# A change to a kernel

A Trainium2 kernel in raw Bass. Each change is traced through the code before it is run; then its result is given, and at the end why.

## The inputs

From the reference program:

~~~python
D_MODEL = 1024
BATCH = 1
SEQ = 128
DEPTH = 2
DEC_BATCH = 1
DEC_SEQ = 512
PAST_LEN = 128
GRID_W = 64
N_EVEN = (DEPTH + 1) // 2
N_ODD = DEPTH // 2
EPS = 1e-6
Q_BLOCK = 128
ROPE_BASE = 10000.0
B_HEADS = 8
B_KV_HEADS = 2
B_HEAD_DIM = 64
A_HEADS = 4
A_QK_DIM = 64
A_V_DIM = 128
A_CHUNK = 64
EVEN_IN = B_HEADS * B_HEAD_DIM + 2 * B_KV_HEADS * B_HEAD_DIM + A_HEADS * (2 * A_QK_DIM + 2 * A_V_DIM) + 4 * A_HEADS
EVEN_MIX = B_HEADS * B_HEAD_DIM + A_HEADS * A_V_DIM
C_HEADS = 8
C_Q_LORA = 384
C_KV_LORA = 256
C_NOPE = 64
C_ROPE = 32
C_V = 64
D_RNN = 512
RG_BLOCKS = 8
RG_BW = D_RNN // RG_BLOCKS
RG_C = 8.0
CONV_W = 4
CONV_LEFT = 2
ODD_IN = C_Q_LORA + C_KV_LORA + C_ROPE + 2 * D_RNN
ODD_MIX = C_HEADS * C_V + D_RNN
N_EXPERTS = 16
EXPERT_FF = 512
EC_CAPACITY = 2
kernel_name = 'hybrid_diffusion_prefix_step'
~~~

The reference program's inputs, by name, type and shape:

~~~text
x_prompt: float32 [1, 128, 1024]
x_sample: float32 [1, 512, 1024]
state_mlstm_C: float32 [1, 1, 2, 4, 64, 128]
state_mlstm_n: float32 [1, 1, 2, 4, 64]
state_mlstm_m: float32 [1, 1, 2, 4]
cache_gqa_k: float32 [1, 1, 128, 2, 64]
cache_gqa_v: float32 [1, 1, 128, 2, 64]
cache_mla_ckv: float32 [1, 1, 128, 256]
cache_mla_krope: float32 [1, 1, 128, 32]
state_rglru_h: float32 [1, 1, 2, 512]
c: float32 [1, 1024]
c_ctx: float32 [1024]
norm1_w: float32 [2, 1024]
norm2_w: float32 [2, 1024]
final_norm_w: float32 [1024]
ada_w: float32 [2, 1024, 6144]
ada_b: float32 [2, 6144]
ev_w_in: float32 [1, 1024, 2320]
ev_w_out: float32 [1, 1024, 1024]
gqa_q_norm: float32 [1, 64]
gqa_k_norm: float32 [1, 64]
mlstm_gate_b: float32 [1, 16]
mlstm_norm_w: float32 [1, 512]
od_w_in: float32 [1, 1024, 1696]
od_w_out: float32 [1, 1024, 1024]
mla_q_norm: float32 [1, 384]
mla_kv_norm: float32 [1, 256]
mla_w_uq: float32 [1, 384, 768]
mla_w_ukv: float32 [1, 256, 1024]
rg_conv_w: float32 [1, 4, 512]
rg_conv_b: float32 [1, 512]
rg_wa: float32 [1, 2, 8, 64, 64]
rg_ba: float32 [1, 2, 512]
rg_wx: float32 [1, 2, 8, 64, 64]
rg_bx: float32 [1, 2, 512]
rg_lambda: float32 [1, 2, 512]
router_w: float32 [2, 1024, 16]
exp_w_gate: float32 [2, 16, 1024, 512]
exp_w_up: float32 [2, 16, 1024, 512]
exp_w_down: float32 [2, 16, 512, 1024]
~~~

## The kernel

This version passes the check below. Parts that the changes do not touch are left out, as marked.

~~~python
import itertools
import math
from contextlib import ExitStack
import concourse.bass as bass
from concourse import mybir
F32 = mybir.dt.float32
F32R = mybir.dt.float32r
U32 = mybir.dt.uint32
I32 = mybir.dt.int32
BF16 = mybir.dt.bfloat16
ALU = mybir.AluOpType
ACT = mybir.ActivationFunctionType
# ... lines 13 to 68 left out
def build(nc, A, O):
    ctx = ExitStack()
    with ctx:
# ... lines 72 to 102 left out
        def keep_busy(pe, n, b):
            for _ in range(n):
                pe.matmul(bank(b, P), ident[:, :], ident[:, :], start=True, stop=True)
# ... lines 106 to 200 left out
        def front():
# ... lines 202 to 262 left out
            with nc.Block("front") as block:
                @block.sync
                def _(sp):
# ... lines 266 to 301 left out
                    for p, (c, k) in enumerate(pieces):
# ... lines 303 to 332 left out
                def _(pe):
# ... lines 334 to 378 left out
                    def gate(step):
# ... lines 380 to 392 left out
                        else:
                            pe.wait_ge(s["gE"], 3)
                            for kind, src in enumerate((g_a, g_w1, g_en, g_wk)):
# ... lines 396 to 445 left out
                def _(act):
# ... lines 447 to 452 left out
                    def weights_high(i):
                        raw, high = weights[i][0:2]
# ... lines 455 to 457 left out
                        for k in range(0, KD, 2):
                            act.activation(high[:, k:k + 2, :], raw[:, k:k + 2, :], ACT.Copy).then_inc(s["whigh"], 1)
# ... lines 460 to 537 left out
                def _(dve):
# ... lines 539 to 561 left out
                    def weights_low(i):
                        raw, high, low = weights[i][0:3]
                        for k in range(0, KD, 2):
                            dve.wait_ge(s["whigh"], 4 * i + k // 2 + 1)
                            dve.tensor_tensor(low[:, k:k + 2, :], raw[:, k:k + 2, :], high[:, k:k + 2, :], ALU.subtract).then_inc(s["wlow"], 1)
# ... lines 567 to 737 left out
        def mlstm():
# ... lines 739 to 763 left out
            with nc.Block("mlstm") as block:
                @block.gpsimd
                def _(pool):
                    for n, (d, i) in enumerate(steps):
# ... lines 768 to 788 left out
                def _(pe):
# ... lines 790 to 856 left out
                    for i, t in enumerate(order):
# ... lines 858 to 872 left out
                    for n in range(TILES):
                        if n < 2:
                            keep_busy(pe, (8, 6)[n], 3)
                        turn(n)
                    keep_busy(pe, 7, 7)
                @block.scalar
                def _(act):
# ... lines 880 to 903 left out
                    for n, (d, i) in enumerate(steps):
# ... lines 905 to 921 left out
                    for n, t in enumerate(order):
# ... lines 923 to 1021 left out
        def attention(name, heads, scale, q_of, k_of, v_of, slots, tmp, extra=None, short=0):
# ... lines 1023 to 1050 left out
            with nc.Block(name) as block:
# ... lines 1052 to 1056 left out
                def _(pe):
# ... lines 1058 to 1082 left out
                    for i in range(N + NB - 1):
                        if i < N:
# ... lines 1085 to 1091 left out
                            for a in range(2 if wide[i] else 1):
                                w = slice(a * HALF, (a + 1) * HALF) if wide[i] else slice(0, short + P)
                                for n, k in enumerate(parts):
# ... lines 1095 to 1190 left out
        def out_splits(l, s):
            def scalar_end(act):
                act.wait_ge(s["w"], 16)
                for k in SPLIT_FIRST[l]:
                    act.activation(wv_high[:, k, :], wv[:, k, :], ACT.Copy).then_inc(s["high"], 1)
            def vector_end(dve):
                for n, k in enumerate(SPLIT_FIRST[l]):
                    dve.wait_ge(s["high"], n + 1)
# ... lines 1199 to 1223 left out
        PLACE_OF = {w: m for m, w in enumerate(EXPERT_ORDER)}
# ... lines 1225 to 1230 left out
        wraw = [nc.alloc_sbuf_tensor_at(f"wraw{i}", [P, 4096], F32, offset=place[n] + 4 * at) for i, (n, at) in enumerate(SLOT_AT)]
# ... lines 1232 to 1247 left out
        def out_and_route(l, early, ready, following, x_in, final_w=None):
# ... lines 1249 to 1350 left out
            def tensor_choice(pe, selected):
# ... lines 1352 to 1354 left out
                keep_busy(pe, 2, 5)
# ... lines 1356 to 1362 left out
                keep_busy(pe, 5, 5)
# ... lines 1364 to 1413 left out
            then = experts(l, ready, routed, following, x_in, final_w)
            with nc.Block(f"out_{l}") as block:
# ... lines 1416 to 1447 left out
                def _(pe):
# ... lines 1449 to 1485 left out
                    keep_busy(pe, 6, 7)
# ... lines 1487 to 1505 left out
                    keep_busy(pe, 20, 3)
                    turn(PT)
                    keep_busy(pe, 6, 3)
                    pe.wait_ge(s["top"], 1)
                    for n, a in enumerate((idxf[0:NE, 0:CAPS], vals[0:NE, 0:CAPS])):
# ... lines 1511 to 1517 left out
                def _(dve):
# ... lines 1519 to 1556 left out
                    for n, k in enumerate(split_later):
# ... lines 1558 to 1647 left out
        def final_norm(x_in, final_w):
# ... lines 1649 to 1659 left out
            def tensor_last(pe):
                def add_rows(t):
                    pe.wait_ge(x_in[t], 16)
                    for h, b in enumerate(BANKS[t]):
# ... lines 1664 to 1707 left out
            def sync_last(sp):
# ... lines 1709 to 1713 left out
            return {"tensor_last": tensor_last, "scalar_before": scalar_before, "scalar_last": scalar_last, "vector_low": vector_low, "vector_last": vector_last, "sync_last": sync_last}
        def experts(l, ready, routed, following, x_in, final_w=None):
# ... lines 1716 to 1737 left out
            def sync(sp):
# ... lines 1739 to 1743 left out
                if following:
                    following["sync_first"](sp)
# ... lines 1746 to 1748 left out
                if following:
                    following["sync_last"](sp, s["mm"])
# ... lines 1751 to 1757 left out
                if finishing:
                    finishing["sync_last"](sp)
            def gpsimd(pool):
# ... lines 1761 to 1780 left out
                if following:
                    following["gpsimd_last"](pool)
                pool.wait_ge(s["sc"], 16 * (NE - 1))
            def tensor(pe):
# ... lines 1785 to 1803 left out
                def first_hidden():
                    pe.wait_ge(s["selc"], 1)
                    for k in range(4):
                        mm = pe.transpose(bank(k // 2)[:, k % 2 * P:(k % 2 + 1) * P], picked_s[:, k, :], ident[:, :])
                    mm.then_inc(s["xT"], 2)
                    for m in (0, 1):
                        pe.wait_ge(ready[m], landed(m))
                    pairs = [[wraw[m][:, k * 512:(k + 1) * 512] for m in (0, 1)] for k in range(KD)]
                    for n, k in enumerate((0, 4, 1, 5, 2, 6, 3, 7)):
                        if n < 3:
                            pe.wait_ge(s["xk"], n + 1)
                        elif n == 3:
                            pe.wait_ge(s["xca"], 1)
                        elif n == 4:
                            pe.wait_ge(s["xcd"], 1)
                        if n == 2:
                            routed["tensor_chosen"](pe)
                        if n == 5:
                            routed["tensor_prompts"](pe, s["sel"])
                        if n == 7:
                            pe.wait_ge(s["selc"], 2)
                            for j in range(2):
                                mm = pe.transpose(bank(j)[:, 0:P], picked_p[:, j, :], ident[:, :])
                            mm.then_inc(s["xT"], 2)
                        samples(2, xgT[:, 0, k, :], pairs[k], n == 0, n == KD - 1)
                    pe.wait_ge(s["xca"], 2)
                    pe.wait_ge(s["xcd"], 2)
                    for k in range(KD):
                        if k == 4:
                            pe.wait_ge(s["gat1"], 16)
                            turn_rows(1, slice(0, CAPS))
                        mm = prompts(4, xgT[:, 0, k, :], pairs[k], k == 0, k == KD - 1)
                    mm.then_inc(s["mm"], 2)
                def into_hidden(e, h):
                    gate_at, up_at = PLACE_OF[0, e], PLACE_OF[1, e]
                    if h == 0:
                        pe.wait_ge(s["xca"], e + 2)
                        pe.wait_ge(s["xcd"], e + 2)
                        if e >= 2:
                            pe.wait_ge(s["hid"], e)
                        for m in (gate_at, up_at):
                            pe.wait_ge(ready[m % NSLOT], landed(m))
                    for k in range(4 * h, 4 * h + 4):
                        pair = [wraw[m % NSLOT][:, k * 512:(k + 1) * 512] for m in (gate_at, up_at)]
                        samples(5, xgT[:, e % 2, k, :], pair, k == 0, k == KD - 1)
                        mm = prompts(3, xgT[:, e % 2, k, :], pair, k == 0, k == KD - 1)
                    if h:
                        mm.then_inc(s["mm"], 2)
                def turn_hidden(e):
                    pe.wait_ge(s["hid"], e + 1)
                    if e:
                        pe.wait_ge(s["hc"], e)
                    for f in range(FB):
                        mm = pe.transpose(bank(6)[:, f * CAP:(f + 1) * CAP], hid[0:CAP, f::FB], ident[0:CAP, 0:CAP])
                    mm.then_inc(s["hT"], 1)
                def down(e):
                    m = PLACE_OF[2, e]
                    pe.wait_ge(s["hc"], e + 1)
                    if 0 < e < NE - 1:
                        pe.wait_ge(s["ys"], e)
                    pe.wait_ge(ready[m % NSLOT], landed(m))
                    b, bp = down_banks(e)
                    for f in range(FB):
                        pair = [wraw[m % NSLOT][:, f * D + c * 512:f * D + (c + 1) * 512] for c in range(2)]
                        samples(b, hidT[:, f, :], pair, f == 0, f == FB - 1)
                        mm = prompts(bp, hidT[:, f, :], pair, f == 0, f == FB - 1)
                    mm.then_inc(s["mm"], 1)
                routed["tensor_choice"](pe, s["sel"])
                first_hidden()
                for e in range(1, NE):
                    into_hidden(e, 0)
                    turn_hidden(e - 1)
                    if 1 < e < NE - 1:
                        turn(e + 1)
                    into_hidden(e, 1)
                    if e == 1:
                        turn(2)
                    down(e - 1)
                turn_hidden(NE - 1)
                if following:
                    following["tensor_last"](pe)
                down(NE - 1)
# ... lines 1886 to 1892 stand in the diff
                        for c in conds:
                            lo, hi = ((0, CAPS), (CAPS, CAP))[c]
                            ins = act.activation(xgT[:, e % 2, k, lo:hi], bank(0)[:, k * CAP + lo:k * CAP + hi], ACT.Identity,
                                                 scale=scale_of[:, c, k:k + 1], bias=shift_of[:, c, k:k + 1])
                    ins.then_inc(s["xca"], 1)
                def modulate_picked(k):
                    return act.activation(xgT[:, 0, k, 0:CAPS], bank(0)[:, k % 4 * P + k // 4 * CAPS:k % 4 * P + (k // 4 + 1) * CAPS], ACT.Identity,
                                          scale=scale_of[:, 0, k:k + 1], bias=shift_of[:, 0, k:k + 1])
                def modulate_prompts(k):
                    return act.activation(xgT[:, :, k, CAPS:CAP], bank(0)[:, 16 * k:16 * k + 2 * CAPP].rearrange("p (e n) -> p e n", e=2), ACT.Identity,
                                          scale=scale_of[:, 1, k:k + 1], bias=shift_of[:, 1, k:k + 1])
                def turned_rows(e):
                    act.wait_ge(s["xT"], 2 * e + 3)
                    if e >= 2:
                        act.wait_ge(s["mm"], PLACE_OF[1, e - 2] + 1)
                    modulate(e, (0, 1) if e > 1 else (0,))
                def turned_hidden(e):
                    act.wait_ge(s["hT"], e + 1)
                    if e:
                        act.wait_ge(s["mm"], PLACE_OF[2, e - 1] + 1)
                    act.activation(hidT, bank(6)[:, 0:FB * CAP].rearrange("p (k c) -> p k c", k=FB), ACT.Copy).then_inc(s["hc"], 1)
                def gate_hidden(e):
                    act.wait_ge(s["mm"], PLACE_OF[1, e] + 1)
                    if e:
                        act.wait_ge(s["hid"], e)
                    b, bp = hidden_banks(e)
                    act.activation(sg[S2, 0:FF], psum[0:CAPS, b, :], ACT.Silu).then_inc(s["hs"], 1)
                    for q in range(2):
                        act.activation(sg[quad(2 + q, CAPP), FF:FF + QP], psum[quad(q, CAPP), bp, 0:QP], ACT.Silu).then_inc(s["hs"], 1)
                routed["scalar_prompts"](act)
                act.wait_ge(s["sel"], 1)
                act.activation(picked_s, bank(1).rearrange("p (k d) -> p k d", k=4), ACT.Copy).then_inc(s["selc"], 1)
                act.wait_ge(s["xT"], 2)
                for k in (0, 4, 1):
                    modulate_picked(k).then_inc(s["xk"], 1)
                modulate_picked(5).then_inc(s["xca"], 1)
                act.wait_ge(s["sel"], 2)
                act.activation(picked_p, bank(3)[:, 0:256].rearrange("p (k d) -> p k d", k=2), ACT.Copy).then_inc(s["selc"], 1)
                act.wait_ge(s["xT"], 4)
                for k in (0, 2, 4):
                    modulate_prompts(k)
                modulate_prompts(6).then_inc(s["xca"], 1)
                for e in range(NE):
                    if e:
                        turned_hidden(e - 1)
                    if e + 1 < NE:
                        turned_rows(e + 1)
                    gate_hidden(e)
                turned_hidden(NE - 1)
                if finishing:
                    finishing["scalar_before"](act)
                def result_high(c):
                    part = slice(c * 512, (c + 1) * 512)
                    act.wait_ge(s["last"], 3 * (c + 1))
                    act.activation(y_high[0:CAP, part], y_last[0:CAP, part], ACT.Copy).then_inc(s["lasthigh"], 1)
                if following:
                    following["scalar_last"](act, s["mm"], result_high)
                else:
                    for c in range(2):
                        result_high(c)
                    finishing["scalar_last"](act)
            def vector(dve, own):
                def modulate(e, conds):
                    for k in range(4, KD):
                        for c in conds:
                            lo, hi = ((0, CAPS), (CAPS, CAP))[c]
                            at = (k - 4) * CAP
                            ins = dve.tensor_scalar(xgT[:, e % 2, k, lo:hi], bank(1)[:, at + lo:at + hi], scale_of[:, c, k:k + 1], shift_of[:, c, k:k + 1],
                                                    ALU.mult, ALU.add)
                    ins.then_inc(s["xcd"], 1)
                def modulate_picked(k):
                    return dve.tensor_scalar(xgT[:, 0, k, 0:CAPS], bank(1)[:, (k % 4 - 2) * P + k // 4 * CAPS:(k % 4 - 2) * P + (k // 4 + 1) * CAPS], scale_of[:, 0, k:k + 1], shift_of[:, 0, k:k + 1],
                                             ALU.mult, ALU.add)
                def modulate_prompts(k):
                    return dve.tensor_scalar(xgT[:, :, k, CAPS:CAP], bank(1)[:, 16 * (k - 1):16 * (k - 1) + 2 * CAPP].rearrange("p (e n) -> p e n", e=2),
                                             scale_of[:, 1, k:k + 1], shift_of[:, 1, k:k + 1], ALU.mult, ALU.add)
                def turned_rows(e):
                    dve.wait_ge(s["xT"], 2 * e + 4)
                    if e >= 2:
                        dve.wait_ge(s["mm"], PLACE_OF[1, e - 2] + 1)
                    modulate(e, (0, 1) if e > 1 else (0,))
                def hidden(e):
                    if e:
                        dve.wait_ge(s["hT"], e)
                    dve.wait_ge(s["hs"], 3 * e + 1)
                    b, bp = hidden_banks(e)
                    dve.tensor_tensor(hid[0:CAPS, :], sg[S2, 0:FF], psum[S2, b, :], ALU.mult)
                    dve.wait_ge(s["hs"], 3 * e + 3)
                    for q in range(2):
                        ins = dve.tensor_tensor(hid[CAPS:CAP, q * QP:(q + 1) * QP], sg[quad(2 + q, CAPP), FF:FF + QP], psum[quad(2 + q, CAPP), bp, 0:QP], ALU.mult)
                    ins.then_inc(s["hid"], 1)
                def weigh_sample(e, y, c):
                    rows = slice(c * CAPS, (c + 1) * CAPS)
                    return dve.scalar_tensor_tensor(out=y[0:CAPS, c * 512:(c + 1) * 512], in0=psum[rows, down_banks(e)[0], :], scalar=gd[rows, 0, e:e + 1], in1=g2s[rows, :],
                                                    op0=ALU.mult, op1=ALU.mult)
                def weigh_prompt(e, y, q):
                    rows = quad(q, CAPP)
                    return dve.scalar_tensor_tensor(out=y[CAPS:CAP, q * QP:(q + 1) * QP], in0=psum[rows, down_banks(e)[1], 0:QP],
                                                    scalar=gd[rows, 1, e:e + 1], in1=g2p[rows, :], op0=ALU.mult, op1=ALU.mult)
                def weigh(e):
                    dve.wait_ge(s["mm"], PLACE_OF[2, e] + 1)
                    if e:
                        dve.wait_ge(s["sc"], 16 * e)
                    else:
                        dve.wait_ge(s["g2"], 16 * 6)
                        dve.wait_ge(s["gates"], 6)
                    for c in range(2):
                        weigh_sample(e, ye, c)
                    for q in range(4):
                        ins = weigh_prompt(e, ye, q)
                    ins.then_inc(s["ys"], 1)
                routed["vector_choice"](dve, own)
                dve.wait_ge(s["xT"], 2)
                for k in (2, 6, 3):
                    modulate_picked(k)
                modulate_picked(7).then_inc(s["xcd"], 1)
                routed["vector_chosen"](dve)
                dve.wait_ge(s["xT"], 4)
                for k in (1, 3, 5):
                    modulate_prompts(k)
                modulate_prompts(7).then_inc(s["xcd"], 1)
                for c in range(2):
                    dve.tensor_copy(gd[c * CAPS:(c + 1) * CAPS, 0, :], gate[0:CAPS, :]).then_inc(s["gates"], 1)
                for q in range(4):
                    dve.tensor_copy(gd[quad(q, CAPP), 1, :], gate[CAPS:CAP, :]).then_inc(s["gates"], 1)
                for e in range(NE):
                    if e + 1 < NE:
                        turned_rows(e + 1)
                    hidden(e)
                    if e:
                        weigh(e - 1)
                dve.tensor_copy(idf[0:CAP, :], idx[:, NE - 1:NE]).then_inc(s["idf"], 1)
                if following:
                    following["vector_before"](dve)
                dve.wait_ge(s["ids"], 16)
                dve.wait_ge(s["idf"], 1)
                dve.tensor_scalar(pick_last[0:CAP, :], ids[0:CAP, :], idf[0:CAP, :], None, ALU.is_equal)
                dve.wait_ge(s["mm"], M)
                for c in range(2):
                    for q in (2 * c, 2 * c + 1):
                        weigh_prompt(NE - 1, y_last, q).then_inc(s["last"], 1)
                    weigh_sample(NE - 1, y_last, c).then_inc(s["last"], 1)
                for c in range(2):
                    part = slice(c * 512, (c + 1) * 512)
                    dve.wait_ge(s["lasthigh"], c + 1)
                    if finishing:
                        finishing["vector_low"](dve, c)
                    else:
                        dve.tensor_tensor(y_low[0:CAP, part], y_last[0:CAP, part], y_high[0:CAP, part], ALU.subtract)
                if finishing:
                    finishing["vector_last"](dve)
            return {"sync": sync, "gpsimd": gpsimd, "tensor": tensor, "scalar": scalar, "vector": vector}
        pc = Carve(projf)
        po = pc(TILES, ODD_TOK)
        XL = NT + 7
        XS, XPR = 2, NS + 5
        CW, CP = XPR + NP - XS + 1, XPR - XS
        xp = pc(4, XL)
        xg = pc(4, NT)
        rgbd_at = pc.at
        rgbd = pc(16, P)
        xc = [pc(CW)] + [xp[:, f, 0:CW] for f in range(3)]
        tabs_c, kr_rows = pc(ST, 2, CROPE), pc(CROPE)
        rgbd_low = Carve(proj_r, rgbd_at)(16, P)
        wkv = rgbd.rearrange("p a n -> p (a n)")
        wkn, wvc = (wkv[:, i * 1024:(i + 1) * 1024].rearrange("p (k n) -> p k n", k=2) for i in range(2))
        wuq = Carve(ringf)(3, CH * CQK)
        xmf = xm[:, :, :].rearrange("p a b -> p (a b)")
        modf = modrow[:, :, :].rearrange("p a b -> p (a b)")
        gate_tiles = [(ringf, 8192 + 1280 * n) for n in range(2)] + [(ringf, 2560 + 1280 * n) for n in range(4)] + [(holdf, 0), (xmf, 0)]
        Rt = [x[:, a:a + NT] for x, a in gate_tiles]
        It = [x[:, a + NT:a + 2 * NT] for x, a in gate_tiles]
        th = [holdf[:, 1280:1280 + NT], xmf[:, 1280:1280 + NT]] + [ringf[:, 20736 + NT * n:20736 + NT * (n + 1)] for n in range(6)]
        nq, nkv, tq = ringf[:, 7680:7680 + CQL], modf[:, NT:NT + CKVL], modf[:, 0:NT]
        ck_rows = ringf[:, 12032:12288]
        qT2 = Carve(projf)(CH, NT)
        SLOT_C = [projf[:, 5120 + 2560 * i:7680 + 2560 * i].rearrange("p (j n) -> p j n", j=TILES) for i in range(2)]
        kT2 = Carve(ringf, 10752)(CH, NT + P)
        v2 = [ringf[:, 8192 + 512 * n:8704 + 512 * n] for n in range(TILES)] + [xmf[:, 512:1024]]
        MLA_TOP = 16896
        Qr = Carve(ringf, MLA_TOP)(TILES, CH * CQK)
        xrc = Carve(xr[:, :, :].rearrange("p a b -> p (a b)"))
        cqT, ckvT = xrc(3, NT), xrc(2, NT + P)
        xtc = Carve(xT[:, 0:4, :].rearrange("p a b -> p (a b)"))
        ra, rb = xtc(ST, CH * CROPE), xtc(ST, CH * CROPE)
        ROWS = [("rg_conv_w", 16), ("rg_conv_b", 4), ("rg_ba", 8), ("rg_bx", 8), ("rg_lambda", 8), ("state_rglru_h", 8)]
        NROW = 5 * KD + sum(c for _, c in ROWS)
        row_at = dict(zip([nm for nm, _ in ROWS], itertools.accumulate([5 * KD] + [c for _, c in ROWS])))
        keep = sb("keep", [P, 272])
        prow, par, sp_ = keep[0:NROW, 0:128], keep[:, 128:128 + NROW], keep[:, 224:232]
        e_, z_, z2, p_ = (keep[:, 232 + 8 * i:240 + 8 * i] for i in range(4))
        rgbd_high = [Carve(hold_r, 512 * f)(4, P) for f in range(3)] + [Carve(ring_r, 2048)(4, P)]
        CW2 = CW
        xc_halves = [[ring_r[:, a + CW2 * i:a + CW2 * i + CW] for i in range(2)] for a in (12288, 12288 + 2 * CW2, 12288 + 4 * CW2, 21760)]
        GSPANS = ((0, 3 * P), (3 * P, CW - 3 * P))
        LAT = 416
        PAIRS = tuple((k, k + 2) for k in range(0, KD, 2))
        HALVES = ((0, 5), (5, KD))
        ODD_CUTS = [(ODD_TOK, 512, 4 * 4096, PAIRS, (2 * 4096,)), (0, LAT, 5 * 4096, PAIRS, (3 * 4096,)),
                    (LAT, ODD_TOK - LAT, 0, HALVES, (20480, 23808)), (ODD_TOK + 512, 512, 4 * 4096, PAIRS, (3 * 4096,))]
        def odd_weight(i):
            c, n, raw_at, parts, high_at = ODD_CUTS[i]
            if len(high_at) == 1:
                high = cube(ring_r, high_at[0], n)
                pieces = [high[:, a:b, :] for a, b in parts]
            else:
                pieces = [ring_r[:, at:at + (b - a) * n].rearrange("p (k n) -> p k n", n=n) for (a, b), at in zip(parts, high_at)]
            columns = [x[:, k, :] for x, (a, b) in zip(pieces, parts) for k in range(b - a)]
            return (cube(ringf, raw_at, n), list(zip(parts, pieces)), cube(ring_r, raw_at, n),
                    A["od_w_in"][0, :, c:c + n].rearrange("(k p) n -> p k n", p=P), columns)
        odd_w = [odd_weight(i) for i in range(len(ODD_CUTS))]
        def odd_ahead():
            s = {n: sem("n1a_" + n) for n in ("rows", "turnrows", "par", "own", "whigh", "w0", "w1", "w2")}
            def sync_first(sp):
                for cond in range(2):
                    sp.dma_start(prow[2 * KD * cond:2 * KD * (cond + 1), :], mod_rows[1, cond, 0:2 * D].rearrange("(k p) -> k p", p=P)).then_inc(s["rows"], 16)
                sp.dma_start(prow[4 * KD:5 * KD, :], A["norm1_w"][1].rearrange("(k p) -> k p", p=P)).then_inc(s["rows"], 16)
                for nm, c in ROWS:
                    a = A[nm]
                    names = {3: "a b (f p) -> (a b f) p", 2: "a (f p) -> (a f) p", 4: "a b c (f p) -> (a b c f) p"}[len(a.shape)]
                    sp.dma_start(prow[row_at[nm]:row_at[nm] + c, :], a.rearrange(names, p=P)).then_inc(s["rows"], 16)
            def sync_last(sp, mm):
                for i, used in enumerate((41, 43, 46)):
                    sp.wait_ge(mm, used)
                    sp.dma_start(odd_w[i][0], odd_w[i][3]).then_inc(s[f"w{i}"], 16)
            def tensor_last(pe):
                pe.wait_ge(s["rows"], 16 * 9)
                pe.transpose(bank(7)[:, 0:NROW], prow, ident[0:NROW, 0:NROW]).then_inc(s["turnrows"], 1)
            def scalar_last(act, mm, result_high):
# ... lines 2122 to 2131 stand in the diff
                dve.wait_ge(s["turnrows"], 1)
                dve.tensor_copy(par, bank(7)[:, 0:NROW]).then_inc(s["par"], 1)
                dve.wait_ge(s["par"], 1)
# ... lines 2135 to 2140 stand in the diff
                    dve.tensor_tensor(lo[:, a:b, :], raw[:, a:b, :], high, ALU.subtract)
            def gpsimd_last(pool):
                raw, highs, lo = odd_w[1][0:3]
                for n in (2, 3):
# ... lines 2145 to 2151 stand in the diff
                                             "ssq", "root", "recip", "turned", "tmp", "xhigh", "xlow", "mm", "act", "dve", "own", "aown",
                                             "conv", "chigh", "clow", "ghigh", "glow", "gmm", "sg", "y", "ex", "b", "sqrt", "h", "sum", "gelu", "fin", "cend",
                                             "sq", "root2", "norm", "t", "tc", "qmm", "qc", "q2", "kvmm", "mc", "qt", "qtc", "krd", "out", "outh")}
            ssq, rstd = small[:, 0:TILES], small[:, 8:8 + TILES]
            ssq2, rs2 = small[:, 16:26], small[:, 32:42]
            cend = small[:, 184:192]
            diag = small[:, 320:576].rearrange("p (a c) -> p a c", a=2)
            krot = small[:, 320:320 + 2 * ST * CROPE].rearrange("p (a t d) -> p a t d", a=2, t=ST)
            KR0 = CQL + CKVL
            junk = xg.rearrange("p f n -> p (f n)")[:, 0:D]
            UB = 4
            SEL_BANK = (0, 2, 6, 2, 2)
            SPANS = ((0, NS), (NS, NP))
            XSPANS = ((0, 3 * P), (3 * P, 2 * P))
            PIECES = {3: (0, 2), 4: (2, 4)}
            SPLIT_AT = {0: 0, 2: 4, 3: 4 + len(HALVES)}
            units = [("po0", t, 0) for t in range(ST)]
            units += [("xp", 0, 0), ("xp", 1, 0), ("po0", PT, 0)]
            units += [("xp", f, sp_n) for f, sp_n in ((0, 1), (1, 1), (2, 0), (2, 1), (3, 0), (3, 1))]
            units += [("po1", t, 0) for t in range(TILES)]
            units += [("xg", f, sp_n) for f in range(4) for sp_n in range(2)]
            N = len(units)
            XP_END, PO0_END, PO1_END = 13, 7, 18
            WOF = {"xp": 0, "po0": 1, "po1": 2, "xg": 3}
            by_dve = [1 if what == "po0" else 0 for what, _, _ in units]
            def act_done(n):
                return n + 1 - sum(by_dve[:n + 1])
            def dve_done(n):
                return sum(by_dve[:n + 1])
            def parcol(nm, i):
                return par[:, row_at[nm] + i:row_at[nm] + i + 1]
            def quarters(x, lead):
                return x.rearrange(f"p {lead} (a u i) -> p {lead} a u i", a=2, u=2)
            plan = [("sel", 0), ("sel", 1), ("sel", 2), ("add", 0), ("add", 1), ("xs", 0), ("turn", 0), ("add", 2), ("xs", 1), ("sel", 3), ("apply", 0),
                    ("turn", 1), ("unit", 0), ("add", 3), ("xs", 2), ("apply", 1), ("sel", 4), ("turn", 2), ("unit", 1), ("add", 4), ("xs", 3), ("apply", 2),
                    ("evict", 0), ("turn", 3), ("unit", 2), ("xs", 4), ("apply", 3), ("evict", 1), ("turn", 4), ("unit", 3), ("split", 0), ("apply", 4), ("evict", 2), ("soft", 0)]
            plan += [("evict", 3), ("unit", 4), ("unit", 5), ("evict", 4), ("unit", 6), ("evict", 5), ("evict", 6), ("unit", 7), ("evict", 7), ("conv", 0),
                     ("wsplit", 0), ("wsplit", 1), ("unit", 8), ("sqq", 0), ("evict", 8), ("xsplit", 0), ("conv", 1), ("wsplit", 2), ("wsplit", 3), ("split", 2),
                     ("unit", 9), ("evict", 9), ("xsplit", 1), ("unit", 10), ("evict", 10), ("conv", 2), ("unit", 11), ("evict", 11), ("xsplit", 2), ("unit", 12),
                     ("evict", 12), ("conv", 3), ("gate", 0), ("unit", 13), ("evict", 13), ("gate", 1), ("unit", 14), ("evict", 14), ("gate", 2), ("xsplit", 3),
                     ("unit", 15), ("evict", 15), ("gate", 3), ("unit", 16), ("evict", 16), ("split", 3), ("gate", 4), ("gate", 5), ("split", 4),
                     ("unit", 17), ("evict", 17), ("gate", 6), ("unit", 18), ("gate", 7), ("tanh", 0), ("tanh", 1),
                     ("tanh", 2), ("tanh", 3), ("evict", 18), ("unit", 19), ("evict", 19), ("tanh", 4), ("sq", 0), ("unit", 20), ("evict", 20), ("tanh", 5), ("unit", 21), ("evict", 21),
                     ("tanh", 6), ("tanh", 7), ("root2", 0), ("scan", 0), ("unit", 22), ("evict", 22), ("unit", 23), ("evict", 23), ("scan", 1),
                     ("unit", 24), ("evict", 24), ("unit", 25), ("evict", 25), ("pt", 0), ("scan", 2), ("pt", 1), ("pt", 2), ("scan", 3),
                     ("uq", 0), ("uq", 1), ("scan", 4), ("scan", 5), ("pt", 3), ("uq", 2), ("uq", 3), ("scan", 6), ("scan", 7), ("gelu", 0),
                     ("pt", 4), ("uq", 4), ("uq", 5), ("pt", 5)]
            plan += [("uq", n) for n in range(6, 2 * TILES)]
            plan += [("kv", n) for n in range(8 + TILES + 1)]
            plan += [("qt", n) for n in range(2 * TILES)]
            def tc_done(i):
                return 2 + 3 * i
            with nc.Block("odd_front") as block:
                @block.sync
                def _(sp):
                    sp.wait_ge(s["zero"], 1)
                    for d in range(2):
                        for kind, nm in enumerate(("rg_wa", "rg_wx")):
                            for r in range(2):
                                b4 = rgbd.rearrange("p (d w f) n -> p d w f n", d=2, w=2)
                                sp.dma_start(b4[r * 64:r * 64 + 64, d, kind, :, r * 64:r * 64 + 64],
                                             A[nm][0, d].rearrange("(f r) a b -> r a f b", r=2)[r]).then_inc(s["rg"], 16)
                    for dst, src in [(tabs_c, A["rope_c"]), (nq, A["mla_q_norm"].to_broadcast([P, CQL])), (nkv, A["mla_kv_norm"].to_broadcast([P, CKVL])),
                                     (kr_rows, A["cache_mla_krope"][0, 0])]:
                        sp.dma_start(dst, src).then_inc(s["tabs"], 16)
                    sp.wait_ge(s["mm"], XP_END)
                    sp.dma_start(odd_w[3][0], odd_w[3][3]).then_inc(s["wxg"], 16)
                    sp.dma_start(ck_rows, A["cache_mla_ckv"][0, 0]).then_inc(s["ck"], 16)
                    sp.wait_ge(s["gmm"], 16)
                    u4 = A["mla_w_ukv"][0].rearrange("(k p) (h u d) -> k u p h d", p=P, u=2, d=CNOPE)
                    for k in range(2):
                        sp.dma_start(wkn[:, k, :].rearrange("p (h d) -> p h d", d=CNOPE), u4[k, 0]).then_inc(s["kvw"], 16)
                        sp.dma_start(wvc[:, k, :].rearrange("p (h d) -> p h d", d=CV), u4[k, 1]).then_inc(s["kvw"], 16)
                    sp.wait_ge(s["mm"], PO1_END)
                    sp.dma_start(wuq, A["mla_w_uq"][0].rearrange("(k p) n -> p k n", p=P)).then_inc(s["wuq"], 16)
                    sp.wait_ge(s["norm"], TILES)
                    sp.dma_start(O[7][0, 0], po[:, PT, CQL:CQL + CKVL]).then_inc(s["out"], 16)
                    sp.dma_start(O[8][0, 0], po[:, PT, KR0:KR0 + CROPE]).then_inc(s["out"], 16)
                    sp.wait_ge(s["cend"], 8)
                    for d in range(2):
# ... lines 2232 to 2237 left out
                def _(pe):
# ... lines 2239 to 2248 left out
                    def unit(n):
                        what, t, span = units[n]
                        i = WOF[what]
                        w, w_low = odd_w[i][4], [odd_w[i][2][:, k, :] for k in range(KD)]
# ... lines 2253 to 2275 left out
                    def gates_of(n):
# ... lines 2277 to 2282 left out
                        for d in (n % 2,):
                            for kind in range(2):
# ... lines 2285 to 2289 left out
                                for j, (at, w) in enumerate(GSPANS):
# ... lines 2291 to 2367 left out
                    keep_busy(pe, 8, 2)
                @block.scalar
                def _(act):
# ... lines 2371 to 2377 left out
                    def weights_high(i, lo=0, hi=4):
                        raw, highs = odd_w[i][0:2]
# ... lines 2380 to 2383 left out
                        for n, ((a, b), high) in list(enumerate(highs))[lo:hi]:
                            if i == 3:
                                act.wait_ge(s["gmm"], (4, 8, 12, 12)[n])
                            act.activation(high, raw[:, a:b, :], ACT.Copy).then_inc(s["whigh"], 1)
# ... lines 2388 to 2526 left out
                def _(dve):
# ... lines 2528 to 2539 left out
                    def weights_low(i, lo=0, hi=4):
                        raw, highs, low = odd_w[i][0:3]
                        for n, ((a, b), high) in list(enumerate(highs))[lo:hi]:
                            if i >= 2:
                                dve.wait_ge(s["whigh"], SPLIT_AT[i] - 4 + n + 1)
                            dve.tensor_tensor(low[:, a:b, :], raw[:, a:b, :], high, ALU.subtract).then_inc(s["wlow"], 1)
# ... lines 2546 to 2581 left out
                    def scan(n):
# ... lines 2583 to 2586 left out
                        for i, (lo, w) in enumerate(SPANS):
# ... lines 2588 to 2689 left out
        early = {n: sem("e0_" + n) for n in ("w", "gm", "x", "high", "low")}
# ... lines 2691 to 2699 left out
        early = {n: sem("e1_" + n) for n in ("w", "gm", "x", "high", "low")}
# ... lines 2701 to 2740 left out
def kernel(**inputs):
# ... lines 2742 to 2750 left out
    O = [nc.dram_tensor(f"out_{i}_dram", shape, F32, kind="ExternalOutput").ap() for i, shape in enumerate(OUTS)]
# ... lines 2752 to 2754 left out
~~~

## The check

Each version is built for the chip and then run in the instruction-level simulator with its race detector on. The run must end, and the outputs must be finite and agree with the reference within bounds. A version can fail by a data race, a semaphore race, a deadlock, NaN or inf, wrong values, a read of memory that it has not written, or a refusal by the build. The simulator fills memory that was never written with NaN and refuses most reads of bytes that still belong to an earlier tile.

## Change 1, to the kernel above

~~~diff
--- before.py
+++ after.py
@@ -1886,7 +1886,7 @@
                 if finishing:
                     finishing["tensor_last"](pe)
                 else:
-                    keep_busy(pe, 18, 6)
+                    keep_busy(pe, 30, 6)
             def scalar(act):
                 def modulate(e, conds):
                     for k in range(4):
@@ -2122,10 +2122,11 @@
                 for i, free in ((1, 44), (0, 46)):
                     act.wait_ge(s[f"w{i}"], 16)
                     act.wait_ge(mm, free)
-                    for n, ((a, b), high) in enumerate(odd_w[i][1]):
+                    for (a, b), high in odd_w[i][1]:
                         act.activation(high, odd_w[i][0][:, a:b, :], ACT.Copy).then_inc(s["whigh"], 1)
-                        if i == 0 and n < 2:
-                            result_high(n)
+                    if i == 1:
+                        result_high(0)
+                        result_high(1)
                 act.wait_ge(s["w2"], 16)
             def vector_before(dve):
                 own = Steps(dve, s["own"])
@@ -2135,6 +2136,7 @@
                 for c in range(2):
                     scale = par[:, 2 * KD * c + KD:2 * KD * (c + 1)]
                     own(dve.scalar_tensor_tensor(out=scale, in0=scale, scalar=1.0, in1=par[:, 4 * KD:5 * KD], op0=ALU.add, op1=ALU.mult))
+            def vector_after(dve):
                 raw, highs, lo = odd_w[1][0:3]
                 for n, ((a, b), high) in enumerate(highs[0:2]):
                     dve.wait_ge(s["whigh"], n + 1)
@@ -2145,7 +2147,7 @@
                     (a, b), high = highs[n]
                     pool.wait_ge(s["whigh"], n + 1)
                     pool.tensor_tensor(lo[:, a:b, :], raw[:, a:b, :], high, ALU.subtract)
-            return {"gpsimd_last": gpsimd_last, "sync_first": sync_first, "sync_last": sync_last, "tensor_last": tensor_last, "scalar_last": scalar_last,
+            return {"gpsimd_last": gpsimd_last, "vector_after": vector_after, "sync_first": sync_first, "sync_last": sync_last, "tensor_last": tensor_last, "scalar_last": scalar_last,
                     "vector_before": vector_before}
         def odd_front(x_in):
             s = {n: sem("n1_" + n) for n in ("zero", "rg", "tabs", "wxg", "ck", "kvw", "wuq", "whigh", "wlow", "diag", "tmpa", "ab", "sel", "add", "sc", "q",
~~~

### Trace

1. The diff, hunk by hunk.
 - `keep_busy(pe, 18, 6)` becomes `keep_busy(pe, 30, 6)`: twelve more TensorE matmuls into bank 6, non-finishing layer only.
 - `scalar_last`: `result_high(0)` and `result_high(1)` move to after the four casts of i == 1, ahead of i == 0. Touches `last`, `lasthigh`, `whigh`, `y_high`.
 - `vector_before` is cut in two: the subtraction of `odd_w[1]` pieces 0 and 1 now sits in a new function `vector_after`.
 - The returned dict gains the key `"vector_after"`.

2. Bank 6. Could the twelve extra matmuls overwrite what ScalarE still reads there? `turned_hidden(NE - 1)` reads `bank(6)` and increments `hc` to 16. TensorE runs `down(NE - 1)` before `keep_busy`, and `down` begins with `pe.wait_ge(s["hc"], e + 1)`, which is 16. The last bank-6 read is therefore complete. The banks of `down_banks` are in left-out lines, but the bank number is the same as for the earlier 18 matmuls. The extra ones only lengthen the tail.

3. `scalar_last`, run by hand. For i = 1 ScalarE waits `w1` ≥ 16 and `mm` ≥ 44, and four casts raise `whigh` to 1, 2, 3, 4. Then `result_high(0)` waits `last` ≥ 3 and `result_high(1)` waits `last` ≥ 6. For i = 0 it then waits `w0` ≥ 16 and `mm` ≥ 46, and `whigh` goes to 8.

4. Can the new position hang? `last` comes from VectorE after `dve.wait_ge(s["mm"], M)`. TensorE reaches its last `mm` increment through `hc`, `ready` and the `turnrows` work. The last `hc` comes from `turned_hidden(NE - 1)`, before `scalar_last`. The six weighings need no ScalarE result between c = 0 and c = 1, so `last` reaches 6 without `lasthigh`. VectorE then waits `lasthigh` 1 and 2, both given. GpSimd waits `whigh` 3 and 4, given by the i = 1 casts. The chain has no cycle in it.

5. `vector_before` after the cut: it waits `turnrows`, copies `par`, and forms the two scales. The removed part held `dve.wait_ge(s["whigh"], n + 1)` for n = 0, 1 and
 `dve.tensor_tensor(lo[:, a:b, :], raw[:, a:b, :], high, ALU.subtract)`. Who calls the replacement?

6. The whole `vector` function of `experts` is printed. It has `following["vector_before"](dve)`, then the `ids` and `idf` waits, the weighings, the `lasthigh` loop with the `y_low` subtraction, and `if finishing: finishing["vector_last"](dve)`. It has no `following["vector_after"]`. The diff adds none either, only the definition and the dict key. A call in left-out lines would have looked up a key that the passing dict lacked, since those lines are unchanged. On what is printed, `vector_after` is defined and never issued.

7. What stays undone? `PAIRS` is (0,2), (2,4), (4,6), (6,8). GpSimd's `for n in (2, 3)` writes `lo` for k = 4 to 7. Pieces 0 and 1, k = 0 to 3, were VectorE's. Is there another writer in `odd_front`? `SPLIT_AT` has keys 0, 2 and 3 only, and the plan's `("split", ...)` entries start after unit 3; `weights_low` indexes `SPLIT_AT[i]` only for i ≥ 2. Its body with i = 1 would rewrite GpSimd's half too, so weight 1 is evidently finished ahead.

8. What do those bytes hold? `odd_weight` returns `cube(ringf, raw_at, n)` as raw and `cube(ring_r, raw_at, n)` as low, at the same offset 5 * 4096. The names and offsets point to one memory in two dtypes, with the subtraction done in place; the allocation is left out. Then k = 0 to 3 of low still hold the raw weights, written by the `w1` DMA, which ScalarE awaited. That is neither unwritten memory nor an unordered read.

9. The consequence: `unit` takes `w, w_low = odd_w[i][4], [odd_w[i][2][:, k, :] ...]`. For "po0", i = 1. High plus low should restore w; for k = 0 to 3 it gives about w + w = 2w, for k = 4 to 7 it gives w. So 416 columns (384 of `C_Q_LORA`, 32 of the latent) are formed with half of the contraction doubled. A later normalisation cannot cancel it, as only half of the sum is scaled.

10. Weighing: the bank-6 matmuls and the moved `result_high` calls are closed by `hc` and by `last`. The uncalled `vector_after` acts on every schedule and raises no stall, since nothing waits on that subtraction. The values stay finite, so the forecast is an output off the reference. A secondary possibility, should `ring_r` be separate memory, is a read of unwritten bytes.

Verdict before the run: it gives wrong values (chance of passing: 4 in 100).

### Result

The version read memory that it had not written, or went out of bounds.

~~~text
RuntimeError: Attempt to read data for sbuf tensor ring_rounded_49 (id: 13) accessed memory that's potentially conflicting with
  - ring (line 74, 
~~~

## Trying a fix

Step 6 found it: `vector_after` is never issued. The message, cut after "line 74,", has `ring_rounded_49` read over bytes still held by `ring`: the aliasing of step 8, refused before its doubled sums could appear. The repair calls `following["vector_after"](dve)` after the `lasthigh` loop.

~~~diff
--- before.py
+++ after.py
@@ -2042,4 +2042,6 @@
                 if finishing:
                     finishing["vector_last"](dve)
+                if following:
+                    following["vector_after"](dve)
             return {"sync": sync, "gpsimd": gpsimd, "tensor": tensor, "scalar": scalar, "vector": vector}
         pc = Carve(projf)
~~~

VectorE again writes k = 0 to 3 of `lo`, after `whigh` 1 and 2, so the low half belongs to `ring_rounded` before `odd_front` reads it. ScalarE raises those counts before either `result_high`, and the new call follows both `lasthigh` waits, so no cycle forms. GpSimd keeps k = 4 to 7. The remaining risk is the moved `result_high` calls meeting a left-out alias, which the `last` waits make unlikely. Chance of passing: 93 in 100.

The patched version passed the check.

The run confirms that issuing `vector_after` removes the refused read; the patched version was not run on a chip. It cures the fault, because the missing subtraction is done again, after the `lasthigh` loop. It gives up no part of the change. The pass covers the longer `keep_busy` and the moved `result_high` calls only together with the call. The worry about a left-out alias was a guess, and the check found none.

## Why change 1 failed

The rule comes from the check as stated: most reads are refused where the bytes still belong to another tensor, even if a DMA has filled them. Before the change, the VectorE loop in `vector_before` wrote k = 0 to 3 of `lo`. The allocation of the two tensors and the matmuls of `unit` that use `w_low` stand in left-out lines: the message shows that the two tensors share memory, and that `unit` makes the refused read is inferred.

A chip has no such ownership check. It would likely read the raw weights as the low part and form about twice the product for half of the contraction: wrong values, not run.

The trace in hindsight. The trace found the uncalled function (steps 5 to 7) and the stale bytes, but step 8 closed wrongly: "That is neither unwritten memory nor an unordered read." It treated bytes written by a DMA under `ringf` as written for a read through `ring_r`. The check printed above says that the simulator "refuses most reads of bytes that still belong to an earlier tile", and `odd_weight` prints the two names at one `raw_at`. That pointed to a refused read before the run.

Step 9's arithmetic describes what a run without that check would compute; the simulator stops before it. Step 10 inherits the error and admits a read fault only "should `ring_r` be separate memory", when sharing the memory under another name is what triggers it.

Step 4's finding of no cycle holds, and the patched version ran to its end with the moved calls in place.

To carry over. When a change moves a block into a new callback, look for its call; if the block wrote a buffer that overlays another tensor, and without the block that other tensor is the last to have written the bytes, the simulator refuses most later reads of them through the buffer's name, where a chip could give wrong values.
